# A change to a kernel

A Trainium2 kernel in Tile. Each change is traced through the code before it is run; then its result is given, and at the end why.

## The inputs

From the reference program:

~~~python
D_MODEL = 1024
BATCH = 1
SEQ = 512
DEPTH = 2
NSA_HEADS = 8
NSA_GROUPS = 2
NSA_HEADS_PER_GROUP = NSA_HEADS // NSA_GROUPS
HEAD_DIM = 64
NSA_WIDTH = NSA_HEADS * HEAD_DIM
NSA_KV = NSA_GROUPS * HEAD_DIM
CMP_BLOCK = 32
CMP_STRIDE = 16
CMP_HIDDEN = 128
SLC_BLOCK = 64
SLC_TOPK = 16
WINDOW = 512
NSA_QBLOCK = 64
GLA_HEADS = 4
GLA_KEY_HEAD = 64
GLA_VALUE_HEAD = 128
GLA_KEY_DIM = GLA_HEADS * GLA_KEY_HEAD
GLA_VALUE_DIM = GLA_HEADS * GLA_VALUE_HEAD
GLA_GATE_RANK = 16
GLA_TAU = 16.0
GLA_CHUNK = 64
ROPE_THETA = 10000.0
NORM_EPS = 1e-6
N_BRANCHES = 2
IN_SPLITS = (NSA_WIDTH, NSA_KV, NSA_KV, NSA_KV, NSA_KV, NSA_KV, NSA_KV, 3 * NSA_HEADS, NSA_WIDTH,
             GLA_KEY_DIM, GLA_KEY_DIM, GLA_VALUE_DIM, GLA_GATE_RANK, GLA_VALUE_DIM, N_BRANCHES * D_MODEL)
D_IN = (2 * NSA_WIDTH + 6 * NSA_KV + 3 * NSA_HEADS + 2 * GLA_KEY_DIM + 2 * GLA_VALUE_DIM
        + GLA_GATE_RANK + N_BRANCHES * D_MODEL)
kernel_name = 'nsa_gla_gated_hybrid_trunk'
def setup_inputs(seed: int = 0) -> dict:
    key = jax.random.key(seed)
    ks = jax.random.split(key, 16)
    L, D = DEPTH, D_MODEL
    nrm = lambda k, shape, fan_in: jax.random.normal(k, shape, jnp.float32) * fan_in ** -0.5
    small = lambda k, shape, s: s * jax.random.normal(k, shape, jnp.float32)
    return {
        'x': jax.random.normal(ks[0], (BATCH, SEQ, D), jnp.float32),
        'g_pre': 1.0 + small(ks[1], (L, D), 0.01),
        'w_in': nrm(ks[2], (L, D, D_IN), D),
        'cmp_pos_k': small(ks[3], (L, CMP_BLOCK, HEAD_DIM), 0.02),
        'cmp_w1_k': nrm(ks[4], (L, CMP_BLOCK, HEAD_DIM, CMP_HIDDEN), CMP_BLOCK * HEAD_DIM),
        'cmp_w2_k': nrm(ks[5], (L, CMP_HIDDEN, HEAD_DIM), CMP_HIDDEN),
        'cmp_pos_v': small(ks[6], (L, CMP_BLOCK, HEAD_DIM), 0.02),
        'cmp_w1_v': nrm(ks[7], (L, CMP_BLOCK, HEAD_DIM, CMP_HIDDEN), CMP_BLOCK * HEAD_DIM),
        'cmp_w2_v': nrm(ks[8], (L, CMP_HIDDEN, HEAD_DIM), CMP_HIDDEN),
        'gla_w_a': nrm(ks[9], (L, GLA_GATE_RANK, GLA_KEY_DIM), GLA_GATE_RANK),
        'gla_b_a': small(ks[10], (L, GLA_KEY_DIM), 0.1),
        'gla_g_norm': 1.0 + small(ks[11], (L, GLA_VALUE_HEAD), 0.01),
        'w_up_nsa': nrm(ks[12], (L, NSA_WIDTH, D), NSA_WIDTH),
        'w_up_gla': nrm(ks[13], (L, GLA_VALUE_DIM, D), GLA_VALUE_DIM),
        'w_out': nrm(ks[14], (L, D, D), D),
        'g_post': 1.0 + small(ks[15], (L, D), 0.01),
    }
def setup_inputs(seed=0):
    import zlib
    import numpy as np
    out = dict(_drawn_inputs(seed))
    spreads = {}
    factors = {'cmp_pos_k': 64.0,
     'cmp_pos_v': 25.388,
     'gla_g_norm': 14.619,
     'g_post': 14.293,
     'cmp_w1_k': 3.6,
     'cmp_w2_k': 3.465}
    for name, (base, spread) in spreads.items():
        noise = np.random.default_rng([zlib.crc32(name.encode()), seed]).standard_normal(out[name].shape)
        drawn = base * np.exp(spread * noise) if base else spread * noise
        out[name] = jnp.asarray(drawn.astype(out[name].dtype))
    for name, factor in factors.items():
        out[name] = (out[name] * factor).astype(out[name].dtype)
    return out
~~~

## The kernel

This version passes the check below.

~~~python
from contextlib import ExitStack
import numpy as np
import concourse.bass as bass
import concourse.tile as tile
from concourse import mybir
from concourse._compat import with_exitstack
F32 = mybir.dt.float32
F32R = mybir.dt.float32r
BF = mybir.dt.bfloat16
I32 = mybir.dt.int32
AF = mybir.ActivationFunctionType
OP = mybir.AluOpType
X = mybir.AxisListType.X
PSUM = bass.MemoryType.PSUM
L, S, D = 2, 512, 1024
KT = D // 128
ST = S // 128
NEG = -1e30
EPS = 1e-6
Q0, KC0, VC0, KS0, VS0, KW0, VW0, NG0, NZ0 = 0, 512, 640, 768, 896, 1024, 1152, 1280, 1304
GQ0, GK0, GV0, GA0, GR0, MG0 = 1816, 2072, 2328, 2840, 2856, 3368
def _pair_cols(base):
    return [np.concatenate([base + p * 64 + np.arange(64), base + (p + 4) * 64 + np.arange(64)])
            for p in range(4)]
def _plan():
    c = [("A0", 888), ("A1", 888), ("A2", 592)]
    c += [(f"gv{i}", 1024) for i in range(4)]
    c += [(n, 1024) for n in ("gq0", "gk0", "gq1", "gk1", "kc", "vc", "gr0", "w1k0", "w1k1", "w1v0",
                              "w1v1", "ks", "kw", "q0", "gr1", "gr2", "gr3", "q1", "nz0", "q2", "nz1", "q3",
                              "nz2", "nz3")]
    for f in range(8):
        c += [(f"mgg{f}", 1024), (f"ug{f}", 512)]
    for f in range(8):
        c += [(f"mgn{f}", 1024), (f"un{f}", 512)]
        if f >= 2:
            c += [(f"wo{f - 2}", 1024)]
    c += [(f"wo{k}", 1024) for k in (6, 7)]
    off, o = {}, 0
    for n, w in c:
        off[n] = (o, w)
        o += w
    return c, off, o
PLAN, OFF, WTOT = _plan()
ORDER = [n for n, _ in PLAN]
FILL = [(1.6, 1.6, 1.6, 1.6), (1.0, 0.7, 0.9, 1.0), (1.2, 1.0, 1.0, 1.0), (1.5, 1.2, 1.5, 1.8), (1.3, 1.0, 1.0, 1.0)]
SP_POSK, SP_POSV, SP_W2K, SP_W2V, SP_BA, SP_GN, SP_TOT = 0, 32, 64, 128, 192, 194, 195
@with_exitstack
def trunk(ctx, tc, x, wpk, sp, gvec, cs, wa, out):
    nc = tc.nc
    sb = {}
    def pool(name, bufs):
        sb[name] = ctx.enter_context(tc.tile_pool(name=name, bufs=bufs))
    pool("const", 1)
    pool("hT", 4)
    pool("hl", 6)
    pool("oT", 16)
    pool("g", 12)
    pool("a", 18)
    pool("raw", 3)
    pool("p", 8)
    pool("T", 1)
    pool("PT", 2)
    pool("th", 2)
    pool("sm", 4)
    psp = {n: ctx.enter_context(tc.tile_pool(name="ps_" + n, bufs=b, space=PSUM))
           for n, b in (("mm", 3), ("s", 2), ("t", 2), ("o", 1))}
    dram = ctx.enter_context(tc.tile_pool(name="dram", bufs=1, space=bass.MemoryType.DRAM))
    cnt = [0]
    def new(pl, shape=(128, 512), dt=F32, tag=None, bufs=None):
        cnt[0] += 1
        kw = {} if bufs is None else {"bufs": bufs}
        return sb[pl].tile(list(shape), dt, tag=tag or pl, name=f"{tag or pl}_{cnt[0]}", **kw)
    def ps(tag):
        cnt[0] += 1
        return psp[tag].tile([128, 512], F32, tag=tag, name=f"ps_{tag}_{cnt[0]}")
    def const(shape, dt, name):
        return sb["const"].tile(list(shape), dt, tag=name, name=name)
    mm, tp = nc.tensor.matmul, nc.tensor.transpose
    V, A, G = nc.vector, nc.scalar, nc.gpsimd
    dma = nc.sync.dma_start
    ident = const((128, 128), F32, "ident")
    G.memset(ident, 1.0)
    G.affine_select(out=ident, in_=ident, compare_op=OP.is_equal, fill=0.0, base=0,
                    pattern=[[-1, 128]], channel_multiplier=1)
    mhalf = const((128, 16), F32, "mhalf")
    G.memset(mhalf, -0.5)
    x1 = dram.tile([S, D], F32, name="x1")
    SEQ = [(l, n) for l in range(L) for n in ORDER]
    POS = {k: i for i, k in enumerate(SEQ)}
    ready = {}
    issued = [0]
    def load(i):
        l, n = SEQ[i]
        off, w = OFF[n]
        src = wpk[l][:, off:off + w]
        if n.startswith("w1"):
            t = [new("a"), new("a")]
            for h in range(2):
                dma(t[h], src[:, h * 512:(h + 1) * 512])
            ready[l, n] = t
            return
        r = new("raw", (128, 1024))
        dma(r[:, :w], src)
        if n.startswith("wo") or n in ("gv0", "gv3", "gq0", "gk0"):
            pl = "a" if n < "wo4" and n > "wo" else "oT"
            parts = []
            for h in range(2):
                H, Lo = new(pl, dt=F32R), new(pl, dt=F32R)
                rr = r[:, h * 512:(h + 1) * 512]
                A.copy(H, rr)
                V.tensor_sub(Lo, rr, H.bitcast(F32))
                parts.append((H, Lo))
            ready[l, n] = parts
            return
        H, Lo = new("hl", (128, 1024), F32R), new("hl", (128, 1024), F32R)
        A.copy(H[:, :w], r[:, :w])
        (G if i == 1 else V).tensor_tensor(Lo[:, :w], r[:, :w], H[:, :w].bitcast(F32), op=OP.subtract)
        ready[l, n] = (H, Lo)
    def issue(i):
        while issued[0] <= min(i, len(SEQ) - 1):
            load(issued[0])
            issued[0] += 1
    def get(l, n, ahead=2):
        issue(POS[l, n] + ahead)
        return ready.pop((l, n))
    def split3(o, w, h, first, last):
        mm(o, w[0], h[0], start=first, stop=False)
        mm(o, w[0], h[1], start=False, stop=False)
        mm(o, w[1], h[0], start=False, stop=last)
    def fm(l, n, hT, then):
        w = get(l, n)
        o = ps("mm")
        for k in range(KT):
            if type(w) is list:
                wk = [t[:, k % 4 * 128:(k % 4 + 1) * 128] for t in w[k // 4]]
            else:
                wk = [t[:, k * 128:(k + 1) * 128] for t in w]
            split3(o, wk, hT(k), k == 0, k == KT - 1)
            if k == KT - 1:
                then(o)
            yield 0.64
    def rsqrt_mean(ssum, n, width, scale=1.0):
        ms = new("sm", (128, 4), tag="ms")
        V.tensor_scalar(ms[:, :n], ssum, 1.0 / width / scale ** 2, EPS / scale ** 2, op0=OP.mult, op1=OP.add)
        r = new("sm", (128, 4), tag="rs")
        G.tensor_tensor(r[:, :n], ms[:, :n], mhalf[:, :n], op=OP.pow)
        return r
    def load_rows(l, which):
        t = [new("p") for _ in range(2)]
        for h in range(2):
            dma(t[h], gvec[l, which, h * 512:(h + 1) * 512].partition_broadcast(128))
        return t
    def norm_rows(xh, gpre):
        q2 = new("sm", (128, 2), tag="q2")
        xn = [new("p") for _ in range(2)]
        A.activation(xn[0], xh[0], AF.Square, accum_out=q2[:, 0:1])
        V.scalar_tensor_tensor(xn[1], xh[1], 1.0, xh[1], op0=OP.mult, op1=OP.mult, accum_out=q2[:, 1:2])
        qs = new("sm", (128, 1), tag="qs")
        V.tensor_add(qs, q2[:, 0:1], q2[:, 1:2])
        rs = rsqrt_mean(qs, 1, D)
        for h in range(2):
            V.scalar_tensor_tensor(xn[h], xh[h], rs[:, 0:1], gpre[h], op0=OP.mult, op1=OP.mult)
        return xn
    def to_hT(s, xn, HT):
        for h in range(2):
            b = ps("t")
            for j in range(4):
                tp(b[:, j * 128:(j + 1) * 128], xn[h][:, j * 128:(j + 1) * 128], ident)
            b4 = b.rearrange("p (j n) -> p j n", j=4)
            dH = HT[0][h][:, :, s * 128:(s + 1) * 128]
            A.copy(dH, b4)
            V.tensor_sub(HT[1][h][:, :, s * 128:(s + 1) * 128], b4, dH.bitcast(F32))
    def new_hT():
        return [[new("hT", (128, 4, 512), F32R) for _ in range(2)] for _ in range(2)]
    def load_x(src, s, pl="p"):
        xh = [new(pl) for _ in range(2)]
        for h in range(2):
            dma(xh[h], src[s * 128:(s + 1) * 128, h * 512:(h + 1) * 512])
        return xh
    ctx.enter_context(tc.manual_schedule(engines={mybir.EngineType.PE}))
    HT = new_hT()
    xh = load_x(x, 0, "g")
    issue(POS[0, "A0"])
    gpre = load_rows(0, 0)
    xn = norm_rows(xh, gpre)
    def masks():
        tmp = new("g")
        ident_b = const((128, 128), BF, "ident_b")
        V.tensor_copy(ident_b, ident)
        cmask = const((128, 512), BF, "cmask")
        G.memset(tmp, 0.0)
        G.affine_select(out=tmp[:, 384:512], in_=tmp[:, 384:512], compare_op=OP.is_ge, fill=-NEG, base=0,
                        pattern=[[-1, 128]], channel_multiplier=1)
        V.tensor_copy(cmask, tmp)
        pmask = const((128, 4, 2, 32), BF, "pmask")
        t4 = tmp[:, 0:256].rearrange("p (i g j) -> p i g j", i=4, g=2)
        G.affine_select(out=t4, in_=t4, compare_op=OP.is_ge, fill=-NEG, base=-31,
                        pattern=[[128, 4], [0, 2], [-16, 32]], channel_multiplier=1)
        V.tensor_copy(pmask, t4)
        valid = const((128, 1), F32, "valid")
        G.memset(valid, 1.0)
        G.affine_select(out=valid, in_=valid, compare_op=OP.is_ge, fill=0.0, base=-31,
                        pattern=[[0, 1]], channel_multiplier=1)
        gmask = const((128, 128), I32, "gmask")
        G.memset(gmask, 1)
        G.affine_select(out=gmask, in_=gmask, compare_op=OP.is_ge, fill=0, base=0,
                        pattern=[[1, 128]], channel_multiplier=-1)
        G.memset(gmask[0:64, 64:128], 0)
        zero = new("g")[:, 0:128]
        G.memset(zero, 0.0)
        kbd = const((128, 64), F32, "kbd")
        G.memset(kbd, 0.0)
        vbd = [const((128, 128), F32R, f"vbd{i}") for i in range(2)]
        for t in vbd:
            V.tensor_copy(t, zero)
        hidk = const((128, 2, 32), F32, "hidk")
        G.memset(hidk, 0.0)
        hidv = const((128, 2, 32), F32, "hidv")
        G.memset(hidv, 0.0)
        cst = const((128, 2, 512), F32, "cst")
        dma(cst, cs)
        cos, sin = cst[:, 0], cst[:, 1]
        return ident_b, cmask, pmask, valid, gmask, kbd, vbd, hidk, hidv, cos, sin
    late = []
    for l in range(L):
        HTl = HT
        def hT(k):
            return HTl[0][k // 4][:, k % 4], HTl[1][k // 4][:, k % 4]
        def hTs(k, s):
            a, b = hT(k)
            return a[:, s * 128:(s + 1) * 128], b[:, s * 128:(s + 1) * 128]
        spt = new("const", (128, SP_TOT), tag="spt")
        dma(spt, sp[l])
        queue, done = [], set()
        def put(name, gen):
            queue.append((name, gen))
        credit = [0.0]
        def fill(us):
            credit[0] += us
            while credit[0] > 0.3 and queue:
                credit[0] -= step(*queue[0])
        def step(name, gen):
            try:
                return next(gen)
            except StopIteration:
                queue.pop(0)
                done.add(name)
                return 0.0
        def need(name):
            while name not in done:
                step(*queue[0])
        vsw = [new("a", (128, 2, 256)) for _ in range(2)]
        gt = new("sm", (128, 4, 24), tag="gt", bufs=1)
        ga = new("sm", (128, 4, 16), tag="ga", bufs=1)
        def proj_A(s, between=None):
            o = ps("mm")
            for k in range(KT):
                if k == 4 and between:
                    between()
                sl = slice((k % 3) * 296, (k % 3) * 296 + 296)
                w = ready[l, f"A{k // 3}"]
                split3(o[:, :296], hTs(k, s), (w[0][:, sl], w[1][:, sl]), k == 0, k == KT - 1)
            V.tensor_copy(ga[:, s], o[:, 280:296])
            A.activation(gt[:, s], o[:, 256:280], AF.Tanh, scale=0.5)
            A.copy(vsw[s // 2][:, s % 2], o[:, 0:256])
        gv = []
        def proj_gv(s):
            o = ps("mm")
            for k in range(KT):
                w = wgv[k // 2]
                if type(w) is list:
                    w = w[k % 2]
                else:
                    w = [t[:, (k % 2) * 512:(k % 2) * 512 + 512] for t in w]
                split3(o, hTs(k, s), w, k == 0, k == KT - 1)
            t = new("g")
            A.copy(t, o)
            gv.append(t)
        if l == 0:
            to_hT(0, xn, HT)
            issue(POS[0, "A1"])
            xn1 = norm_rows(load_x(x, 1, "g"), gpre)
            issue(POS[0, "A2"])
            for s in range(ST):
                if s + 1 < ST:
                    xn = xn1 if s == 0 else norm_rows(load_x(x, s + 1, "g"), gpre)
                    proj_A(s, lambda: to_hT(s + 1, xn, HT))
                else:
                    proj_A(s)
            ident_b, cmask, pmask, valid, gmask, kbd, vbd, hidk, hidv, cos, sin = masks()
        else:
            issue(POS[l, "A2"])
            for s in range(ST):
                proj_A(s, late.pop() if s == ST - 2 else None)
        for i in range(3):
            ready.pop((l, f"A{i}"))
        wgv = [get(l, f"gv{i}", ahead=3 - i) for i in range(4)]
        wa_f, wa_s, gaT = new("p"), new("p", dt=F32R), new("p", dt=F32R)
        zz = new("p")
        G.memset(zz, 0.0)
        dma(wa_f[0:16, 0:256], wa[l])
        A.copy(gaT[0:96], zz[0:96])
        A.copy(wa_s[0:96, 0:256], zz[0:96, 0:256])
        A.copy(wa_s[0:16, 0:256], wa_f[0:16, 0:256])
        A.copy(wa_s[64:80, 0:256], wa_f[0:16, 0:256])
        V.tensor_sub(wa_s[32:48, 0:256], wa_f[0:16, 0:256], wa_s[0:16, 0:256].bitcast(F32))
        rmask = new("p")
        G.memset(rmask, 1.0)
        G.memset(rmask[:, 0:512:64], 0.0)
        proj_gv(0)
        b = ps("t")
        for s in range(ST):
            tp(b[0:16, s * 128:(s + 1) * 128], ga[:, s], ident)
        A.copy(gaT[0:16], b[0:16])
        A.copy(gaT[32:48], b[0:16])
        V.tensor_sub(gaT[64:80], b[0:16], gaT[0:16].bitcast(F32))
        V.tensor_scalar(gt, gt, 0.5, 0.5, op0=OP.mult, op1=OP.add)
        proj_gv(1)
        issue(POS[l, "gq0"])
        bc, qg, kg, khT, kh_, dec, e123 = [], [], [], [], [], [], []
        for t in range(2):
            o = ps("s")
            mm(o, wa_s[0:96, t * 128:(t + 1) * 128], gaT[0:96], start=True, stop=True)
            z = new("p")
            A.activation(z, o, AF.Identity, bias=spt[:, SP_BA + t:SP_BA + t + 1])
            e = new("p")
            V.scalar_tensor_tensor(e, z, -1.0, z, op0=OP.mult, op1=OP.min)
            A.activation(e, e, AF.Exp)
            A.activation(e, e, AF.Ln, bias=1.0)
            V.scalar_tensor_tensor(z, z, 0.0, e, op0=OP.min, op1=OP.subtract)
            bt = new("g")
            V.tensor_tensor_scan(bt, rmask, z, 0.0, op0=OP.mult, op1=OP.add)
            bc.append(bt)
            if t == 0:
                issue(POS[l, "gk0"])
        for t in range(2):
            b3 = bc[t].rearrange("p (c n) -> p c n", c=8)
            e1, e2, e3 = new("p"), new("p"), new("p")
            V.tensor_sub(e3.rearrange("p (c n) -> p c n", c=8),
                         b3[:, :, 63:64].to_broadcast([128, 8, 64]), b3)
            A.activation(e1, bc[t], AF.Exp, scale=1.0 / 16)
            A.activation(e2, bc[t], AF.Exp, scale=-1.0 / 16)
            A.activation(e3, e3, AF.Exp, scale=1.0 / 16)
            dc = new("sm", (128, 8), tag="dec")
            V.tensor_copy(dc, e1.rearrange("p (c n) -> p c n", c=8)[:, :, 63])
            dec.append(dc)
            e123.append((e1, e2, e3))
        proj_gv(2)
        proj_gv(3)
        def take_gq(t):
            def f(o):
                q_ = new("g")
                V.scalar_tensor_tensor(q_, o, 0.125, e123[t][0], op0=OP.mult, op1=OP.mult)
                qg.append(q_)
            return f
        def take_gk(t):
            def f(o):
                _, e2, e3 = e123[t]
                V.tensor_mul(e3, o, e3)
                k_ = new("g")
                V.tensor_mul(k_, o, e2)
                kg.append(k_)
            return f
        def swish2(pl, dst, i):
            def f(o):
                th = new("th")
                A.activation(th, o, AF.Tanh, scale=0.5)
                dst[i] = new(pl)
                V.scalar_tensor_tensor(dst[i], th, 1.0, o, op0=OP.add, op1=OP.mult)
            return f
        blk = []
        def take_blk(pos):
            def f(o):
                o = o.rearrange("p (j m two) -> p m j two", m=8, two=2)
                E = [new("a"), new("a")]
                for c in range(2):
                    e4 = E[c].rearrange("p (m g j) -> p m g j", m=8, g=2)
                    G.memset(e4[:, :, :, 31:32], 0.0)
                    for g in range(2):
                        for l2 in range(2):
                            pc = pos + l2 * 16 + c * 8
                            V.tensor_tensor(e4[l2 * 64:(l2 + 1) * 64, :, g, 0:31],
                                            o[g * 64:(g + 1) * 64, :, c:c + 31, l2],
                                            spt[g * 64:(g + 1) * 64, pc:pc + 8].unsqueeze(2).to_broadcast([64, 8, 31]),
                                            op=OP.add)
                blk.append(E)
            return f
        hs_ = []
        def cmp_hidden():
            hp = ps("mm")
            w1 = [[t for i in range(2) for t in get(l, f"w1{n}{i}", ahead=0)] for n in "kv"]
            hs = new("p")
            for m in range(16):
                for i in range(2):
                    mm(hp[i * 64:(i + 1) * 64, 0:128], blk[i][m // 8][:, m % 8 * 64:(m % 8 + 1) * 64],
                       w1[i][m // 4][:, (m % 4) * 128:(m % 4 + 1) * 128], start=(m == 0), stop=(m == 15),
                       skip_group_check=True)
                if m == 15:
                    A.activation(hs[:, 0:128], hp[:, 0:128], AF.Tanh, scale=0.5)
                    V.scalar_tensor_tensor(hs[:, 128:256], hs[:, 0:128], 1.0, hp[:, 0:128], op0=OP.add, op1=OP.mult)
                if m % 2:
                    yield 0.5
            hs_.append(hs)
        def cmp_turn():
            hb = ps("t")
            tp(hb[:, 0:128], hs_[0][:, 128:256], ident)
            for i, hid in enumerate((hidk, hidv)):
                A.mul(hid, hb[:, i * 64:(i + 1) * 64].rearrange("p (g j) -> p g j", g=2), 0.5)
            yield 0.1
        def cmp_out():
            c = ps("o")
            c2 = c[:, 64:128]
            for g in range(2):
                mm(c[g * 64:(g + 1) * 64, 0:32], spt[:, SP_W2K:SP_W2K + 64], hidk[:, g], start=True, stop=True)
            mm(c2[0:64], hidv.rearrange("p g j -> p (g j)"), spt[:, SP_W2V:SP_W2V + 64], start=True, stop=True)
            for g in range(2):
                A.copy(kbd[g * 64:(g + 1) * 64, g * 32:g * 32 + 31], c[g * 64:(g + 1) * 64, 0:31])
                rg, cg = slice(g * 32, (g + 1) * 32), slice(g * 64, (g + 1) * 64)
                for i in range(2):
                    r2 = slice(i * 64 + g * 32, i * 64 + (g + 1) * 32)
                    A.copy(vbd[0][r2, cg], c2[rg, 0:64])
                for i in range(2):
                    r2 = slice(i * 64 + g * 32, i * 64 + (g + 1) * 32)
                    V.tensor_sub(vbd[1][r2, cg], c2[rg, 0:64], vbd[0][rg, cg].bitcast(F32))
            yield 0.5
        def rope(src):
            sw = new("p")
            for i in range(4):
                j = i ^ 1
                dma(sw[i * 32:(i + 1) * 32], src[j * 32:(j + 1) * 32])
            V.tensor_mul(sw, sw, sin)
            r_ = new("p")
            G.tensor_tensor(r_, src, cos, op=OP.mult)
            V.tensor_add(r_, r_, sw)
            return r_
        keys = []
        first = [new("a", (128, 2, 2, 128), F32R) for _ in range(2)]
        def take_keys(o):
            kf = new("p")
            A.copy(kf, o)
            kr = rope(kf)
            kk = []
            for g in range(2):
                kh, kl = new("a", dt=F32R), new("a", dt=F32R)
                src = kr[g * 64:(g + 1) * 64]
                A.copy(kh[0:64], src)
                A.copy(kh[64:128], src)
                V.tensor_sub(kl[g * 64:(g + 1) * 64], src, kh[g * 64:(g + 1) * 64].bitcast(F32))
                G.tensor_copy(first[g][:, 0, len(keys)], kh[:, 0:128])
                G.tensor_copy(first[g][g * 64:(g + 1) * 64, 1, len(keys)], kl[g * 64:(g + 1) * 64, 0:128])
                kk.append((kh, kl))
            keys.append(kk)
        PR = [[None, None, None, None] for _ in range(4)]
        def take_q(p):
            def f(o):
                qn = new("a")
                A.mul(qn, o, -0.125)
                qr = rope(qn)
                qst = []
                for g in range(2):
                    q_ = new("a", dt=F32R)
                    src = qr[g * 64:(g + 1) * 64]
                    A.copy(q_[g * 64:(g + 1) * 64], src)
                    V.tensor_sub(q_[(1 - g) * 64:(2 - g) * 64], src, q_[g * 64:(g + 1) * 64].bitcast(F32))
                    qst.append(q_)
                PR[p][0:2] = qn, qst
            return f
        grs = [None] * 4
        oTg = [None] * 4
        osb = []
        def turn_gla(h):
            t, r = h // 2, h % 2
            bk = ps("t")
            for s in range(ST):
                i = s // 2 * 2 + r
                tp(bk[:, s * 128:(s + 1) * 128],
                   osb[i][:, (t * 2 + s % 2) * 128:(t * 2 + s % 2 + 1) * 128], ident)
            f_ = new("p")
            V.scalar_tensor_tensor(f_, bk, spt[:, SP_GN:SP_GN + 1], grs[h], op0=OP.mult, op1=OP.mult)
            H, Lo = new("oT", dt=F32R), new("oT", dt=F32R)
            A.copy(H, f_)
            V.tensor_sub(Lo, f_, H.bitcast(F32))
            oTg[h] = (H, Lo)
            yield 0.43
        def up(f, gate, wn, src, then):
            th = []
            def sig(o):
                th.append(new("th"))
                A.activation(th[0], o, AF.Tanh, scale=0.5)
            yield from fm(l, f"{gate}{f}", hT, sig)
            w = get(l, f"{wn}{f}")
            u = ps("mm")
            for k in range(4):
                sl = slice(k * 128, (k + 1) * 128)
                split3(u, (w[0][:, sl], w[1][:, sl]), src[k], k == 0, k == 3)
                if k == 3:
                    then(th[0], u)
                yield 0.64
        y2 = []
        def take_ug(th, u):
            t_ = new("g")
            V.scalar_tensor_tensor(t_, th, 1.0, u, op0=OP.add, op1=OP.mult)
            y2.append(t_)
        def F(n, then):
            put(n, fm(l, n, hT, then))
        for t in range(2):
            F(f"gq{t}", take_gq(t))
            F(f"gk{t}", take_gk(t))
        F("kc", take_blk(SP_POSK))
        F("vc", take_blk(SP_POSV))
        F("gr0", swish2("oT", grs, 0))
        put("hid", cmp_hidden())
        F("ks", take_keys)
        put("turn", cmp_turn())
        F("kw", take_keys)
        put("cmp", cmp_out())
        F("q0", take_q(0))
        for h in range(4):
            if h < 3:
                F(f"gr{h + 1}", swish2("oT", grs, h + 1))
            put(f"og{h}", turn_gla(h))
        for h in range(4):
            if h < 3:
                F(f"q{h + 1}", take_q(h + 1))
            F(f"nz{h}", (lambda p: lambda o: swish2("oT", PR[p], 2)(o))(h))
        for f in range(8):
            put(f"ug{f}", up(f, "mgg", "ug", oTg, take_ug))
        def khat_turn(t):
            bk = ps("t")
            for s in range(ST):
                tp(bk[:, s * 128:(s + 1) * 128], e123[t][2][:, s * 128:(s + 1) * 128], ident)
            kt_ = new("g")
            A.copy(kt_, bk)
            khT.append(kt_)
        st = []
        def states(t):
            ub = [ps("s"), ps("s")]
            for n in range(7):
                rows = slice((n % 2) * 64, (n % 2) * 64 + 64)
                s = n // 2
                for r in range(2):
                    h = 2 * t + r
                    mm(ub[n % 2][r * 64:(r + 1) * 64, s * 128:(s + 1) * 128],
                       khT[t][rows, s * 128 + r * 64:s * 128 + (r + 1) * 64],
                       gv[s][rows, h * 128:(h + 1) * 128], start=True, stop=True)
            both = new("PT", (128, 2, 4, 128), tag="PT1")
            stt = [both[:, 0], both[:, 1]]
            st.append(stt)
            for n in range(1, 8):
                u = ub[(n - 1) % 2][:, ((n - 1) // 2) * 128:((n - 1) // 2 + 1) * 128]
                d_ = stt[n // 4][:, n % 4]
                if n == 1:
                    V.tensor_copy(d_, u)
                else:
                    V.scalar_tensor_tensor(d_, stt[(n - 1) // 4][:, (n - 1) % 4], dec[t][:, n - 1:n], u,
                                           op0=OP.mult, op1=OP.add)
        am = {}
        def intra(t):
            o = [ps("s"), ps("s")]
            for s in range(ST):
                sl = slice(s * 128, (s + 1) * 128)
                for r in range(2):
                    rr = slice(r * 64, (r + 1) * 64)
                    mm(o[r][:, sl], kg[t][rr, sl], qg[t][rr, sl], start=True, stop=True)
            for r in range(2):
                a_ = new("p")
                G.memset(a_, 0.0)
                V.copy_predicated(a_.rearrange("p (s n) -> p s n", s=4),
                                  gmask[:, None, :].to_broadcast([128, 4, 128]),
                                  o[r].rearrange("p (s n) -> p s n", s=4))
                am[r, t] = a_
        def gla_out(sp_):
            o = [ps("t"), ps("t")]
            parts = [(t, s) for t in range(2) for s in (2 * sp_, 2 * sp_ + 1)]
            for r in range(2):
                for n, (t, s) in enumerate(parts):
                    h = 2 * t + r
                    mm(o[r][:, n * 128:(n + 1) * 128], am[r, t][:, s * 128:(s + 1) * 128],
                       gv[s][:, h * 128:(h + 1) * 128], start=(n == 0), stop=False, skip_group_check=True)
            for n, (t, s) in enumerate(parts):
                for r in range(2):
                    for c in range(2):
                        m = 2 * s + c
                        if m:
                            mm(o[r][c * 64:(c + 1) * 64, n * 128:(n + 1) * 128],
                               qg[t][r * 64:(r + 1) * 64, m * 64:(m + 1) * 64],
                               st[t][m // 4][r * 64:(r + 1) * 64, m % 4], start=False, stop=True,
                               skip_group_check=True)
            for r in range(2):
                osb.append(gla_norm(o[r]))
        def gla_norm(o):
            ob = new("p")
            A.copy(ob, o)
            sq = new("p")
            A.activation(sq, o, AF.Square)
            ssq = new("sm", (128, 4), tag="ssq")
            V.tensor_reduce(ssq, sq.rearrange("p (a n) -> p a n", a=4), axis=X, op=OP.add)
            rs = rsqrt_mean(ssq, 4, 128, 0.5)
            o3 = ob.rearrange("p (a n) -> p a n", a=4)
            V.tensor_mul(o3, o3, rs[:, 0:4].unsqueeze(2).to_broadcast([128, 4, 128]))
            return ob
        need("gk0")
        fill(2.5)
        khat_turn(0)
        need("gk1")
        fill(2.0)
        states(0)
        fill(1.0)
        khat_turn(1)
        fill(2.5)
        intra(0)
        fill(2.5)
        states(1)
        fill(2.5)
        intra(1)
        fill(2.0)
        for sp_ in range(2):
            gla_out(sp_)
            fill(4.0)
        need("og3")
        oTn = [None] * 4
        def cmp_steps(p):
            qn = PR[p][0]
            c = ps("s")[:, 0:256]
            mm(c, ident_b, pmask.rearrange("p i g j -> p (i g j)"), start=True, stop=False,
               skip_group_check=True)
            for i in range(4):
                mm(c[:, i * 64:(i + 1) * 64], qn[:, i * 128:(i + 1) * 128], kbd, start=False, stop=True,
                   skip_group_check=True)
            c3 = c.rearrange("p (a j) -> p a j", j=32)
            mx = new("sm", (128, 8), tag="mx8")
            V.tensor_reduce(mx, c3, axis=X, op=OP.min)
            pc = new("g")
            pc3 = pc[:, 0:256].rearrange("p (a j) -> p a j", j=32)
            V.tensor_sub(pc3, mx.unsqueeze(2).to_broadcast([128, 8, 32]), c3)
            A.activation(pc[:, 0:256], pc[:, 0:256], AF.Exp)
            sm = new("sm", (128, 8), tag="sm8")
            V.tensor_reduce(sm, pc3, axis=X, op=OP.add)
            rc = new("sm", (128, 4, 2), tag="rc8")
            V.reciprocal(sm, sm)
            V.tensor_mul(rc, gt[:, :, 3 * p:3 * p + 13:12], sm.rearrange("p (i g) -> p i g", g=2))
            V.tensor_scalar(rc[:, 0], rc[:, 0], valid, None, op0=OP.mult)
            V.tensor_mul(pc3, pc3, rc.rearrange("p i g -> p (i g)").unsqueeze(2).to_broadcast([128, 8, 32]))
            yield
            bk = ps("t")
            for i in range(4):
                tp(bk[0:64, i * 128:(i + 1) * 128], pc[:, i * 64:(i + 1) * 64], ident)
            pcT = new("p", dt=F32R)
            A.copy(pcT[0:64], bk[0:64])
            V.tensor_sub(pcT[64:128], bk[0:64], pcT[0:64].bitcast(F32))
            yield
            acc = PR[p][3] = ps("o")
            mm(acc, vbd[0], pcT, start=True, stop=False, skip_group_check=True)
            mm(acc, vbd[1], pcT, start=False, stop=False, skip_group_check=True)
            yield
        PT, TT = {}, {}
        def turn(p, br, i, pps):
            ip, n = i // 2, i + 1
            r = (4 * ip + 3) * 64
            if i % 2 == 0:
                TT[p, br] = new("T", (128, 4, r), tag=f"T{ip}")
            T = TT[p, br]
            t = T[:, :, (i % 2) * i * 64:((i % 2) * i + n) * 64].rearrange("p b (j g q) -> p b j g q", j=n, g=2)
            for g in range(2):
                V.transpose(t[:, :, :, g], pps[g][:, :n * 128].rearrange("p (j b q) -> p b j q", j=n, b=4))
            if i % 2:
                cnt[0] += 1
                dr = dram.tile([128, 4, r], F32, tag=f"tp{ip}", name=f"tp_{cnt[0]}", bufs=2)
                dma(dr, T)
                W = PT[p, br, ip] = new("PT", (128, 4, r), tag=f"PT{ip}")
                for b in range(4):
                    dma(W[b * 32:(b + 1) * 32], dr[:, b].rearrange("(a k) r -> k a r", a=4))
        def scores(p, i, brs):
            w = (i + 1) * 128
            ww = w * len(brs)
            both = len(brs) > 1
            o = [ps("s"), ps("s")]
            for n in range(2):
                for g in range(2):
                    rows = slice(g * 64, (g + 1) * 64) if n else slice(0, 128)
                    kn = first[g][rows, n].rearrange("p b n -> p (b n)") if both else keys[brs[0]][g][n][rows, :w]
                    mm(o[g][:, :ww], PR[p][1][g][rows, i * 128:(i + 1) * 128], kn, start=(n == 0), stop=(n == 1),
                       skip_group_check=True)
            pps = [weigh(p, g, i, brs, o[g]) for g in range(2)]
            for n, br in enumerate(brs):
                turn(p, br, i, [t[n] for t in pps])
        def weigh(p, g, i, brs, o):
            h, w = p + 4 * g, (i + 1) * 128
            out = []
            for n, br in enumerate(brs):
                ob = o[:, n * w:(n + 1) * w]
                sx = new("sm", (128, 4), tag="sx", bufs=8)
                pp = new("g")
                V.tensor_tensor_reduce(pp[:, :w], ob, cmask[:, 512 - w:512], 1.0, -3 * NEG,
                                       OP.add, OP.min, sx[:, 0:1])
                A.activation(pp[:, :w], pp[:, :w], AF.Exp, bias=sx[:, 0:1], scale=-1.0,
                             accum_out=sx[:, 1:2])
                V.reciprocal(sx[:, 2:3], sx[:, 1:2])
                V.tensor_scalar(pp[:, :w], pp[:, :w], sx[:, 2:3],
                                gt[:, i, h * 3 + 1 + br:h * 3 + 2 + br], op0=OP.mult, op1=OP.mult)
                out.append(pp)
            return out
        def attn_steps(p, ip, br):
            for i in (2 * ip, 2 * ip + 1):
                if i or not br:
                    scores(p, i, (br,) if i else (0, 1))
                yield
            acc, W = PR[p][3], PT[p, br, ip]
            i0 = 2 * ip
            for j in range(i0 + 2):
                for g in range(2):
                    c0 = br * 128 + g * 64
                    if j <= i0:
                        m = W[:, :, :2 * (i0 + 1) * 64].rearrange("p a (i j g q) -> p i a j g q", i=2, g=2, q=32)
                        m, w = m[:, :, :, j, g], 256
                    else:
                        m, w = W[:, :, (2 * j) * 64 + g * 32:(2 * j) * 64 + g * 32 + 32], 128
                    mm(acc[g * 64:(g + 1) * 64, (i0 + 2) * 128 - w:(i0 + 2) * 128],
                       vsw[j // 2][:, j % 2, c0:c0 + 64], m,
                       start=False, stop=(br == 1 and j == i0 + 1), skip_group_check=True)
            if ip == 1 and br == 1:
                f_ = new("p")
                V.scalar_tensor_tensor(f_, acc, 0.5, PR[p][2], op0=OP.mult, op1=OP.mult)
                H, Lo = new("oT", dt=F32R), new("oT", dt=F32R)
                A.copy(H, f_)
                G.tensor_tensor(Lo, f_, H.bitcast(F32), op=OP.subtract)
                oTn[p] = (H, Lo)
            yield
        steps = []
        for p in range(4):
            steps.append((p, cmp_steps, ()))
            steps += [(p, attn_steps, (ip, br)) for ip in range(2) for br in range(2)]
        live = [f(p, *a) for p, f, a in steps]
        def go(n):
            if 0 <= n < len(steps):
                next(live[n])
        for n in range(len(steps) + 3):
            m = n % 5
            f4 = FILL[m]
            if n < len(steps):
                if m == 0:
                    need(f"q{steps[n][0]}")
                if m == 4:
                    need(f"nz{steps[n][0]}")
            go(n)
            if m == 2:
                go(n - 4)
                go(n - 3)
            fill(f4[0])
            if m == 1:
                go(n - 1)
            fill(f4[1])
            if m != 0:
                go(n)
                fill(f4[2])
            if m == 2:
                go(n - 2)
            if m == 4:
                go(n - 3)
                go(n - 2)
            fill(f4[3])
        need("ug7")
        yT = []
        def take_un(f):
            def g(th, u):
                t_ = new("p")
                V.scalar_tensor_tensor(t_, th, 1.0, u, op0=OP.add, op1=OP.mult)
                G.tensor_tensor(t_, t_, y2[f], op=OP.add)
                if f < 3:
                    both = new("PT", (128, 2, 512), F32R, tag="PT1") if f < 2 else new("T", (128, 2, 512), F32R, tag="T1")
                    H, Lo = both[:, 0], both[:, 1]
                else:
                    H, Lo = new("g", dt=F32R), new("g", dt=F32R)
                A.mul(H, t_, 0.5)
                V.scalar_tensor_tensor(Lo, t_, 0.5, H.bitcast(F32), op0=OP.mult, op1=OP.subtract)
                yT.append((H, Lo))
            return g
        for f in range(8):
            put(f"un{f}", up(f, "mgn", "un", oTn, take_un(f)))
        need("un7")
        src = x if l == 0 else x1
        dst = x1 if l + 1 < L else out
        gpost = load_rows(l, 1)
        if l + 1 < L:
            gpre = load_rows(l + 1, 0)
            HT = new_hT()
        wo = [get(l, f"wo{k}", ahead=0) for k in range(8)]
        for s in range(ST):
            xh = load_x(src, s)
            last = l == L - 1 and s == ST - 1
            pieces = [(0, 0, 512), (1, 0, 256), (1, 256, 512)] if last else [(0, 0, 512), (1, 0, 512)]
            o = [ps("s" if s % 2 and n < 2 else "mm") for n in range(len(pieces))]
            q2 = new("sm", (128, 3), tag="q3")
            tt = [new("p") for _ in range(2)]
            for ns in [[n] for n in range(3)] if last else [[0, 1]]:
                for k in range(KT):
                    yy = [t[:, s * 128:(s + 1) * 128] for t in yT[k]]
                    for n, (h, c0, c1) in [(n, pieces[n]) for n in ns]:
                        mm(o[n][:, :c1 - c0], yy[0], wo[k][h][0][:, c0:c1], start=(k == 0), stop=False)
                        mm(o[n][:, :c1 - c0], yy[0], wo[k][h][1][:, c0:c1], start=False, stop=False)
                    for n, (h, c0, c1) in [(n, pieces[n]) for n in ns]:
                        mm(o[n][:, :c1 - c0], yy[1], wo[k][h][0][:, c0:c1], start=False, stop=(k == KT - 1))
                for n, (h, c0, c1) in [(n, pieces[n]) for n in ns]:
                    sq = new("p")
                    A.activation(sq[:, c0:c1], o[n][:, :c1 - c0], AF.Square, accum_out=q2[:, n:n + 1])
                    V.tensor_mul(tt[h][:, c0:c1], o[n][:, :c1 - c0], gpost[h][:, c0:c1])
            qs = new("sm", (128, 1), tag="qs")
            V.tensor_reduce(qs, q2[:, :len(pieces)], axis=X, op=OP.add)
            rs = rsqrt_mean(qs, 1, D)
            for h, c0, c1 in pieces:
                V.scalar_tensor_tensor(xh[h][:, c0:c1], tt[h][:, c0:c1], rs[:, 0:1], xh[h][:, c0:c1],
                                       op0=OP.mult, op1=OP.add)
                dma(dst[s * 128:(s + 1) * 128, h * 512 + c0:h * 512 + c1], xh[h][:, c0:c1])
            if l + 1 < L:
                if late:
                    late.pop()()
                xn = norm_rows(xh, gpre)
                late.append(lambda s=s, xn=xn, HT=HT: to_hT(s, xn, HT))
_INS = ["x", "wpk", "sp", "gvec", "cs", "wa"]
def _layout(inp):
    f = {k: np.asarray(v) for k, v in inp.items()}
    w = f["w_in"]
    def fmaj(m):
        return m.reshape(m.shape[0] // 128, 128, m.shape[1]).transpose(1, 0, 2).reshape(128, -1)
    wpk = np.empty((L, 128, WTOT), f["x"].dtype)
    qc, nzc = _pair_cols(Q0), _pair_cols(NZ0)
    up_rows = np.concatenate(_pair_cols(0))
    acols = np.concatenate([VS0 + np.arange(128), VW0 + np.arange(128), NG0 + np.arange(24), GA0 + np.arange(16)])
    ar = np.arange(128)
    for l in range(L):
        for n, (o, wd) in OFF.items():
            i = int(n[-1]) if n[-1].isdigit() else 0
            b = n.rstrip("0123456789")
            if b in ("gq", "gk", "gr", "mgg", "mgn"):
                base = {"gq": GQ0, "gk": GK0, "gr": GR0, "mgg": MG0 + D, "mgn": MG0}[b]
                m = fmaj(w[l][:, base + i * 128 + ar])
            elif b in ("kc", "vc", "ks", "kw"):
                m = fmaj(w[l][:, {"kc": KC0, "vc": VC0, "ks": KS0, "kw": KW0}[b] + ar])
            elif b == "q":
                m = fmaj(w[l][:, qc[i]])
            elif b == "nz":
                m = fmaj(w[l][:, nzc[i]])
            elif b == "gv":
                m = fmaj(w[l][i * 256:(i + 1) * 256, GV0:GV0 + 512])
            elif b == "A":
                m = fmaj(w[l][i * 384:(i + 1) * 384][:, acols])
            elif n[:3] in ("w1k", "w1v"):
                m = f["cmp_w1_" + n[2]][l].reshape(16, 128, 128).transpose(1, 0, 2)[:, i * 8:(i + 1) * 8].reshape(128, -1)
            elif b == "un":
                m = fmaj(f["w_up_nsa"][l][up_rows][:, i * 128:(i + 1) * 128])
            elif b == "ug":
                m = fmaj(f["w_up_gla"][l][:, i * 128:(i + 1) * 128])
            else:
                m = f["w_out"][l][i * 128:(i + 1) * 128]
            wpk[l][:, o:o + wd] = m
    sp = np.zeros((L, 128, SP_TOT), f["x"].dtype)
    for l in range(L):
        for o, n in ((SP_POSK, "cmp_pos_k"), (SP_POSV, "cmp_pos_v")):
            t = f[n][l].reshape(16, 2, 64).transpose(2, 1, 0).reshape(64, 32)
            sp[l][:, o:o + 32] = np.concatenate([t, t])
        sp[l][:, SP_W2K:SP_W2K + 64] = f["cmp_w2_k"][l]
        sp[l][:, SP_W2V:SP_W2V + 64] = f["cmp_w2_v"][l]
        sp[l][:, SP_BA:SP_BA + 2] = f["gla_b_a"][l].reshape(2, 128).T
        sp[l][:, SP_GN] = f["gla_g_norm"][l]
    gvec = np.stack([f["g_pre"], f["g_post"]], 1)
    inv = (10000.0 ** (-np.arange(0, 64, 2) / 64)).astype(np.float32)
    ang = np.arange(S, dtype=np.float32)[:, None] * inv[None, :]
    c, s = np.cos(ang).T, np.sin(ang).T
    cs = np.stack([np.concatenate([c, c, c, c]), np.concatenate([-s, s, -s, s])], 1).astype(np.float32)
    return {"x": f["x"].reshape(S, D), "wpk": wpk, "sp": sp, "gvec": gvec, "cs": cs, "wa": f["gla_w_a"]}
def kernel(**inputs):
    import concourse.bacc as _bacc
    from concourse.bass_utils import run_bass_kernel_spmd as _run
    arrays = {k: np.ascontiguousarray(v) for k, v in _layout(inputs).items()}
    nc = _bacc.Bacc("TRN2", target_bir_lowering=False, num_devices=1, dynamic_dma_scratch_size=1024)
    args = [nc.dram_tensor(n, arrays[n].shape, mybir.dt.from_np(arrays[n].dtype), kind="ExternalInput").ap()
            for n in _INS]
    o = nc.dram_tensor("out", (S, D), F32, kind="ExternalOutput").ap()
    with tile.TileContext(nc) as tc:
        trunk(tc, *args, o)
    r = _run(nc, [arrays], core_ids=[0])
    return r.results[0]["out"].reshape(1, S, D)
~~~

## The check

Each version is built for the chip and then run in the instruction-level simulator with its race detector on. The run must end, and the outputs must be finite and agree with the reference within bounds. A version can fail by a data race, a semaphore race, a deadlock, NaN or inf, wrong values, a read of memory that it has not written, or a refusal by the build. The simulator fills memory that was never written with NaN and refuses most reads of bytes that still belong to an earlier tile. Tile gives a tile its slot at its first write; tiles of one tag take their slots in the order in which the code first writes them, while other ready work may be reordered; a deadlock over slots is found when the kernel is built.

## Change 1, to the kernel above

~~~diff
--- before.py
+++ after.py
@@ -57,7 +57,7 @@
     pool("g", 12)
     pool("a", 18)
     pool("raw", 3)
-    pool("p", 8)
+    pool("p", 7)
     pool("T", 1)
     pool("PT", 2)
     pool("th", 2)
@@ -658,7 +658,7 @@
             ip, n = i // 2, i + 1
             r = (4 * ip + 3) * 64
             if i % 2 == 0:
-                TT[p, br] = new("T", (128, 4, r), tag=f"T{ip}")
+                TT[p, br] = new("T", (128, 4, r), tag=f"T{ip}", bufs=2 - ip)
             T = TT[p, br]
             t = T[:, :, (i % 2) * i * 64:((i % 2) * i + n) * 64].rearrange("p b (j g q) -> p b j g q", j=n, g=2)
             for g in range(2):
~~~

### Trace

1. The diff, hunk by hunk.
 - Hunk 1: `pool("p", 7)` takes one 2048-byte slot per partition from tag `p`, leaving seven. It touches every `new("p")`: `load_rows`, `load_x` by default, `norm_rows`, `e123`, `sq`, `tt`, `t_` and others.
 - Hunk 2: `bufs=2 - ip` gives tag `T0` two slots and tag `T1` one. No index, PSUM bank or semaphore is named.

2. Does hunk 2 fit in SBUF? Bytes per partition, each tile rounded up to 32:
 - const 9600, hT 32768, hl 24576, oT 32768, g 24576, a 36864, raw 12288.
 - p 7×2048 = 14336; T 2×3072 + 7168 = 13312.
 - PT 2×3072 + 2×7168 = 20480; th 4096; sm about 2176.
 - The sum is 227840. The Trainium skill's SBUF page gives 224 KiB active, which is 229376. Less the 1024 of `dynamic_dma_scratch_size=1024`, that leaves 228352.
 - The margin is 512 bytes. The old layout came to 226816. Small builder constants are not printed, so the fit is likely but narrow.

3. Does `T1` keep one consistent count? In `turn`, ip=1 gives `bufs=1`. In `take_un`, `new("T", (128, 2, 512), F32R, tag="T1")` takes the pool default of 1, with 4096 bytes inside 7168. The two agree. `T0` appears only in `turn`, and each tile is fully written before `dma(dr, T)`: columns 0:64 for i=0 and 64:192 for i=1, so r=192 is covered. A second slot only lets the next tile start earlier.

4. Tag `p` in the early phase: `gpre` holds 2, `xn` 2 and `xn1` 2, making 6 of 7, since `load_x(x, s + 1, "g")` keeps the rows in `g`. This fits.

5. The gate phase: `wa_f` and `zz` end after a few copies. `wa_s`, `gaT`, `rmask`, z and e make five. Then `e123` holds e1, e2, e3 for two t, which is six, once z, e and `rmask` have drained on ACT and DVE. Six of seven also fits.

6. Tag `p` at the end of layer 0, s=0. First writes in code order:
 - `gpost = load_rows(l, 1)`: 2 live, last read by the `tensor_mul` at s=3.
 - `gpre = load_rows(l + 1, 0)`, since `l + 1 < L`: 4 live, last read in `norm_rows` at s=3.
 - `xh = load_x(src, s)` uses default `pl="p"`: 6 live, read by the residual `scalar_tensor_tensor`.
 - n=0: `sq` takes the seventh slot. Its only access is the Square, so it is released.
 - `V.tensor_mul(tt[h]...)` makes `tt[0]` the seventh live tile.
 - n=1: the second `sq` needs an eighth slot.

7. Can any of those seven tiles be released without the second `sq`?
 - `tt[0]` and `xh` wait for `rs`, which comes from `q2`. Column 1 of `q2` is the `accum_out` of the blocked Square.
 - `gpost` is still wanted for `tt[1]`, which follows `sq` in the tag's order.
 - `gpre` is wanted by `norm_rows(xh, gpre)`, which reads the updated `xh`.
 - At s=0 `late` is empty, so no older `xn` is waiting to drain.
 - All seven therefore depend on the blocked write: a closed cycle.

8. Could reordering avoid it? `tt` is created by `new` before `sq`, but slots go by first write, and the writes run sq, tt[0], sq, tt[1] in the same tag. Other ready work may move, yet none of it is the last reader of one of the seven. With eight slots the same place peaks at gpost 2 + gpre 2 + xh 2 + tt 2 = 8, exactly the old size.

9. A second place agrees: after `tt` is freed, `xn[0]` and `xn[1]` in `norm_rows` join gpost, gpre and xh, which again makes eight. At s=1 the older `xn` can drain through `to_hT` without a `p` slot, so that pair alone is not the obstacle.

10. Weighing: the possible space refusal of step 2 closes with 512 bytes in hand, and hunk 2 is clean. The slot cycle of steps 6 and 7 is certain on every schedule and arises while the kernel is built, before any value is computed. The forecast is a deadlock over tag `p` in layer 0's output projection.

Verdict before the run: it deadlocks (chance of passing: 3 in 100).

### Result

The version deadlocked.

~~~text
DeadlockException: Deadlock detected!
Tile oT_923_4244 (needed by I-4246, InstTensorCopy from kernel.py::110) is waiting for a slot of tag 'oT' of pool 'oT' (bufs=16); all of that tag's slots are held by oT_779_3550, oT_780_3551, oT_781_3554, oT_782_3555, oT_796_3619, oT_797_3620, oT_798_3623, oT_799_3624, oT_803_3656, oT_804_3657, oT_805_3660, oT_806_3661, oT_820_3698, oT_821_3699, oT_822_3702, oT_823_3703.
Tile raw_933_4264 (needed by I-4265, InstDMACopy from kernel.py::103) is waiting for a slot of tag 'raw' of pool 'raw' (bufs=3); all of that tag's slots are held by raw_922_4242, raw_927_4252, raw_930_4258.
Tile hl_928_4254 (needed by I-4256, InstTensorCopy from kernel.py::116) is waiting for a slot of tag 'hl' of pool 'hl' (bufs=6); all of that tag's slots are held by hl_908_4100, hl_909_4101, hl_911_4106, hl_912_4107, hl_914_4112, hl_915_4113.
Tile p_832_3766 (needed by I-3767, InstActivation from kernel.py::805) is waiting for a slot of tag 'p' of pool 'p' (bufs=7); all of that tag's slots are held by p_811_3684, p_812_3685, p_813_3688, p_814_3689, p_824_3706, p_825_3707, p_829_3713.
If the tiles on a line above must be live at the same time, raise bufs= for their tag or give some of them another tag.
  line 879, in kernel: with tile.TileContext(nc) as tc:
~~~

## Trying a fix

Steps 6 and 7 found it: `p_811` and `p_812` are `gpost`, `p_813` and `p_814` `gpre`, `p_824` and `p_825` `xh`, `p_829` is `tt[0]`; `p_832` is the second `sq`, at line 805 with bufs=7. Step 9's pair also needs relief, so `gpost` moves to pool `a`.

~~~diff
--- before.py
+++ after.py
@@ -146,6 +146,6 @@
         G.tensor_tensor(r[:, :n], ms[:, :n], mhalf[:, :n], op=OP.pow)
         return r
-    def load_rows(l, which):
-        t = [new("p") for _ in range(2)]
+    def load_rows(l, which, pl="p"):
+        t = [new(pl) for _ in range(2)]
         for h in range(2):
             dma(t[h], gvec[l, which, h * 512:(h + 1) * 512].partition_broadcast(128))
@@ -781,5 +781,5 @@
         src = x if l == 0 else x1
         dst = x1 if l + 1 < L else out
-        gpost = load_rows(l, 1)
+        gpost = load_rows(l, 1, "a")
         if l + 1 < L:
             gpre = load_rows(l + 1, 0)
~~~

Without `gpost`, layer 0 holds `gpre`, `xh`, `tt[0]` and the second `sq`: six of seven; `norm_rows` also peaks at six, and an older `xn` drains through `to_hT`. In `a`, `wo0` to `wo3` hold 16 of 18, and `vsw` has ended, so `gpost` fits exactly. No pool grows. The remaining risks are the 512-byte space margin and a layer 1 fault that the first deadlock hid. Chance of passing: 88 in 100.

The patched version passed the check.

The pass confirms the cycle over tag `p`, the space, and that layer 1 hid no further fault; the patched version was not run on a chip. The patch cures the fault for the check and keeps both lines of the change. It gives up the two free slots of `a` during the projection. Pool `g`, where `yT` holds ten of twelve there, looks like another place, untested.

## Why change 1 failed

The deciding rule comes from the message and the check text: a tile that needs a slot waits while every slot of its tag is held, and no order of the ready work helps when each holder's last use depends on the blocked write. Before the change, the eighth slot of tag `p` protected the projection: the second `sq` took it and was released, and then `tt[1]` could follow.

On a chip. The build stops while the instructions are being ordered, so no program exists and nothing reaches a chip.

The trace in hindsight. Steps 6 and 7 decided it, and they hold. Step 2 left the space open with 512 bytes in hand; the patched version keeps the same pool sizes and passed, so the layout fits. Steps 4 to 6 pass from the gate phase to the projection without counting `am`, `osb` and the `rope` tiles; the patched version passed with seven slots there too. The second place of step 9, `xn` beside `gpost`, `gpre` and `xh`, also needs eight at s=0; the first deadlock came before it, and moving `gpost` brings it down to six.

To carry over. When a tag loses a slot, find the place where its tiles are live together, count long-lived rows and scratch in first-write order, and test whether at least one holder can reach its last use without the tile still waiting; the wait is a deadlock only if none can. A repair can move a long-lived pair to a tag that has free slots at that place.
